# A change to a kernel

A Trainium2 kernel in raw Bass. Each change is traced through the code before it is run; then its result is given, and at the end why.

## The inputs

From the reference program:

~~~python
D_MODEL = 1024
BATCH = 1
SEQ = 256
DEPTH = 2
EPS = 1e-6
D_FF = 2816
CONV_WIDTH = 4
D_RG = D_MODEL // 2
RG_BLOCKS = 8
RG_C = 8.0
ML_HEADS = 4
D_ML = D_MODEL // 2
ML_HEAD_DIM = D_ML // ML_HEADS
ML_CHUNK = 128
D_AB_IN = 2 * D_RG + 4 * D_ML + 2 * ML_HEADS
NSA_HEADS = 16
NSA_GROUPS = 4
NSA_HEAD_DIM = 64
NSA_KV = NSA_GROUPS * NSA_HEAD_DIM
NSA_WIDTH = NSA_HEADS * NSA_HEAD_DIM
CMP_BLOCK = 32
CMP_STRIDE = 16
CMP_HIDDEN = 256
SEL_BLOCK = 64
SEL_TOPN = 8
WINDOW = 256
NSA_QBLOCK = 64
NSA_BRANCHES = 3
D_NSA_IN = NSA_WIDTH + 6 * NSA_KV + NSA_BRANCHES * NSA_HEADS
FORCED_SCORE = 1e6
N_EVEN = (DEPTH + 1) // 2
N_ODD = DEPTH // 2
DEPTH_2 = 1
CTX_LEN = 256
GRID_W = 64
POOL_WINDOWS = (2, 4, 8, 16)
POOL_WIDTH = D_MODEL // 2
POOL_GROUP = POOL_WIDTH // len(POOL_WINDOWS)
RET_HEADS = 4
RET_DK = 128
RET_DV = 256
RET_CHUNK = 128
ROPE_BASE = 10000.0
QK_WIDTH = RET_HEADS * RET_DK
V_WIDTH = RET_HEADS * RET_DV
OFF_POOL = 0
OFF_Q = OFF_POOL + POOL_WIDTH
def setup_inputs(seed=0):
    out = dict(first_inputs(seed))
    for name, value in second_inputs(seed + 1).items():
        if name != "x":
            out[name + "_2"] = value
    return out
def setup_inputs(seed=0):
    import zlib
    import numpy as np
    out = dict(_drawn_inputs(seed))
    spreads = {}
    factors = {'rg_b_r': 27.541,
     'rg_b_i': 8.0,
     'ml_conv_b': 5.144,
     'ml_b_i': 64.0,
     'nsa_pe_k': 8.0,
     'nsa_k_b1': 39.263,
     'nsa_v_b1': 7.943,
     'nsa_b_gate': 4.309,
     'norm_mix_g_2': 7.103,
     'norm_ffn_g_2': 36.376,
     'pool_scale_2': 3.134,
     'ret_norm_g_2': 24.036,
     'final_g_2': 7.757}
    for name, (base, spread) in spreads.items():
        noise = np.random.default_rng([zlib.crc32(name.encode()), seed]).standard_normal(out[name].shape)
        drawn = base * np.exp(spread * noise) if base else spread * noise
        out[name] = __import__('jax').numpy.asarray(drawn.astype(out[name].dtype))
    for name, factor in factors.items():
        out[name] = (out[name] * factor).astype(out[name].dtype)
    return out
~~~

## The kernel

This version passes the check below. Parts that the changes do not touch are left out, as marked.

~~~python
import concourse.bass as bass
from concourse import mybir
import numpy as np
from contextlib import ExitStack
F32 = mybir.dt.float32
F32R = mybir.dt.float32r
U32 = mybir.dt.uint32
ALU = mybir.AluOpType
ACT = mybir.ActivationFunctionType
AX = mybir.AxisListType
P = 128
T = 256
TT = T // P
D = 1024
KD = D // P
# ... lines 16 to 42 left out
        self.sem, self.base = sem, 0
    def at(self, n):
        return self.sem, n + self.base
# ... lines 46 to 54 left out
        self.nc, self.tag, self.at, self.end = nc, tag, start, end
    def __call__(self, name, cols, parts=P, dt=F32):
# ... lines 57 to 67 left out
class Kernel:
# ... lines 69 to 81 left out
        self.ident = keep("ident", P)
        self.gains = keep("gains", 8 * KD).rearrange("p (n k) -> p n k", n=8)
        self.stat = keep("stat", 64)
        self.modT = keep("modT", 48 * 2).rearrange("p (c s) -> p c s", s=2)
# ... lines 86 to 110 left out
    def counters(self, *names):
        return [self.counter(n) for n in names]
# ... lines 113 to 115 left out
        at = (n - self.first) % RAW * TILE
        return self.raw[:, at:at + TILE]
    def parts(self, n):
        at = (n - self.first) % SPLIT * TILE
# ... lines 120 to 130 left out
    def make_high(self, act, n, loop=0):
# ... lines 132 to 137 left out
        self.nc.scalar.activation(self.parts(n)[0], self.raw_slot(n), ACT.Copy).then_inc(self.high_done.sem, 1)
# ... lines 139 to 185 left out
    def product(self, out, stationary, moving, start, stop):
        (sh, sl), (mh, ml) = stationary, moving
        mm = self.nc.tensor.matmul
        mm(out, sh, mh, start=start, stop=False)
        mm(out, sh, ml, start=False, stop=False)
        return mm(out, sl, mh, start=False, stop=stop)
    def highs_from_psum(self, act, b0, out, filled, made, scale=None, bias=None):
        s_ = self.nc.scalar
# ... lines 194 to 209 left out
        v_ = self.nc.vector
# ... lines 211 to 221 left out
    def norm_parts(self, src, outT, scale, bias, tag, work):
        nc, stat, ps = self.nc, self.stat, self.psum
        ss, rstd = stat[:, 0:TT], stat[:, TT:2 * TT]
        xs, split = work, isinstance(outT, tuple)
        squared, mean, root, scaled, turned, high, evac = self.counters(
            "nrm_squared", "nrm_mean", "nrm_root", "nrm_scaled", "nrm_turned", "nrm_high", "nrm_low")
        def on_act(act):
# ... lines 229 to 236 left out
            for k in (2, 3, 6, 7):
                act.wait_ge(*turned.at(k // 2 + 1))
# ... lines 239 to 241 left out
        def on_dve(dve):
# ... lines 243 to 253 left out
            for k in (0, 1, 4, 5):
                dve.wait_ge(*turned.at(k // 2 + 1))
# ... lines 256 to 261 left out
        def on_pe(pe):
            pe.wait_ge(*scaled.at(TT))
            for b in range(KD // 2):
# ... lines 265 to 268 left out
                last.then_inc(turned.sem, 1)
# ... lines 270 to 280 left out
    def start(self):
        nc = self.nc
        (here,) = self.counters("start_loaded")
        with nc.Block() as block:
            @block.sync
            def _(sp):
                sp.dma_start(self.x, self.dram["x"].rearrange("(t p) d -> p t d", p=P)).then_inc(here.sem, 16)
                sp.dma_start(self.ident, self.dram["ident"]).then_inc(here.sem, 16)
# ... lines 289 to 299 left out
    def ffn(self, g0, gain):
        nc, ps = self.nc, self.psum
        work = self.arena(f"ffn{g0}")
# ... lines 303 to 308 left out
        silu = self.counters("ffn_silu0", "ffn_silu1")
        made = self.counters("ffn_h0", "ffn_h1")
        turned = self.counters("ffn_turned0", "ffn_turned1")
# ... lines 312 to 319 left out
        with nc.Block() as block:
# ... lines 321 to 327 left out
            def _(pe):
# ... lines 329 to 340 left out
                def turn(i, loop):
                    for t in range(TT):
# ... lines 343 to 346 left out
                        last.then_inc(turned[t].sem, 1)
# ... lines 348 to 378 left out
            def _(act):
                norm_act(act)
                def step(i, loop=0, tiles=0):
# ... lines 382 to 386 left out
                    for t in range(TT):
                        if i:
                            act.wait_ge(*made[t].at(loop * 2 + i))
                        nc.scalar.activation(sg[t], bank(i, t)[:, 0:256], ACT.Silu).then_inc(silu[t].sem, 1)
# ... lines 391 to 401 left out
            def _(dve):
                norm_dve(dve)
                def step(i, loop=0):
                    for t in range(TT):
                        dve.wait_ge(*silu[t].at(loop + (i + 1)))
                        if i:
                            dve.wait_ge(*turned[t].at(loop + i))
# ... lines 409 to 412 left out
                    for t in range(TT):
                        dve.wait_ge(*turned[t].at(loop + (i + 1)))
# ... lines 415 to 447 left out
    def ring_tile(self, pe, g0, t):
        if g0 + t not in self.waited:
            self.waited.add(g0 + t)
            self.need(pe, g0 + t)
        return self.raw_slot(g0 + t)
    def mm(self, out, lhsT, rhs, start, stop):
        ins = self.nc.tensor.matmul(out, lhsT, rhs, start=start, stop=stop)
        if self.owed:
            self.owed -= 1
            ins.then_inc(self.released.sem, 1)
        return ins
    def give_back(self, t):
        self.owed += 1
    def flush(self, pe, done):
        pe.wait_ge(*done)
        while self.owed:
            self.owed -= 1
            pe.sem_inc(self.released.sem, 1)
# ... lines 466 to 487 left out
    def ab(self):
        nc, ps, G = self.nc, self.psum, G_AB
        v_, s_ = nc.vector, nc.scalar
        self.begin_stage()
        work = self.arena("ab", whole=True)
# ... lines 493 to 516 left out
        small, done, freed, conv, z = self.counters("ab_small", "ab_done", "ab_freed", "ab_conv", "ab_padded")
        norm_act, norm_dve, norm_pe, norm_end = self.norm_parts(
            self.x, self.xw, self.gains[:, 1, :], None, "ab", xs)
        with nc.Block() as block:
            @block.sync
            def _(sp):
                for dst, name in ((taps.rearrange("p m k -> p (m k)"), "ab_taps"), (cols.rearrange("p n c -> p (n c)"), "ab_cols"),
                                  (wif.rearrange("p k f -> p (k f)"), "ab_if"), (bif, "ab_b"),
                                  (mask, "ab_mask"), (sel, "ab_sel")):
                    sp.dma_start(dst, self.dram[name]).then_inc(small.sem, 16)
# ... lines 527 to 535 left out
            def _(pe):
# ... lines 537 to 552 left out
                pe.wait_ge(*small.at(96))
# ... lines 554 to 559 left out
            def _(act):
# ... lines 561 to 576 left out
                act.wait_ge(*small.at(96))
# ... lines 578 to 583 left out
            def _(dve):
                norm_dve(dve)
                link = Chain(dve, self.dve_chain)
                dve.wait_ge(*small.at(96))
# ... lines 588 to 609 left out
        r1, r3, r4, turned, colsr, mrow, sdone, e1, e2, pready, pv, hn, n1, n2, n3, turn2, yb = self.counters(
# ... lines 611 to 613 left out
        with nc.Block() as block:
# ... lines 615 to 621 left out
            def _(pe):
# ... lines 623 to 643 left out
                last.then_inc(turned.sem, 1)
# ... lines 645 to 666 left out
            def _(act):
# ... lines 668 to 684 left out
                act.wait_ge(*turned.at(1))
# ... lines 686 to 693 left out
                for h in range(4):
                    act.wait_ge(*pv.at(h + 1))
                    s_.activation(Hn[:, :, h, :], ps[h % 2][:, :].rearrange("p (t n) -> p t n", t=2)[:, :, 0:129],
                                  ACT.Copy).then_inc(hn.sem, 1)
# ... lines 698 to 784 left out
        nc, ps = self.nc, self.psum
# ... lines 786 to 814 left out
        work = self.arena(name)
# ... lines 816 to 846 left out
    def nsa(self):
        nc, ps, G = self.nc, self.psum, G_NSA
        v_, s_ = nc.vector, nc.scalar
        self.begin_stage()
        SC = NSA_DH ** -0.5
        work = self.arena("nsa", whole=True)
# ... lines 853 to 882 left out
        small, done, fa, fd, z, gsum = self.counters("nsa_small", "nsa_done", "nsa_freed_act", "nsa_freed_dve",
# ... lines 884 to 887 left out
        with nc.Block() as block:
            @block.sync
            def _(sp):
                for dst, name in ((w2.rearrange("p k n -> p (k n)"), "nsa_w2"), (pe_, "nsa_pe"), (b1, "nsa_b1"),
# ... lines 892 to 894 left out
                    sp.dma_start(dst, self.dram[name]).then_inc(small.sem, 16)
                sp.dma_start(gb, self.dram["nsa_gb"].partition_broadcast(P).rearrange("p a d -> p (a d)")).then_inc(small.sem, 16)
                self.loads(sp, G + 12)
            @block.gpsimd
            def _(pool):
                self.make_lows(pool, G + 12)
                g_ = nc.gpsimd
                g_.memset(causal[:, P:T], 0.0).then_inc(z.sem, 1)
                for i in range(2):
                    g_.memset(X[i][:, 4, :], 0.0).then_inc(z.sem, 1)
                    g_.memset(hid[i].rearrange("p c g n -> p (c g n)"), 0.0).then_inc(z.sem, 1)
                g_.memset(kcT, 0.0).then_inc(z.sem, 1)
            @block.tensor
            def _(pe):
                norm_pe(pe)
                for n in range(UNITS):
# ... lines 911 to 923 left out
                    else:
                        pe.wait_ge(*small.at(16 * 9))
# ... lines 926 to 943 left out
            def _(act):
                norm_act(act)
                for n in range(0, 22, 2):
                    act.wait_ge(*done.at(n + 1))
                    unit(n, lambda o, i: s_.activation(o, i, ACT.Copy))[-1].then_inc(fa.sem, 1)
# ... lines 949 to 952 left out
            def _(dve):
# ... lines 954 to 957 left out
                dve.wait_ge(*small.at(16 * 9))
                dve.wait_ge(*done.at(23))
                v_.tensor_tensor(gates.rearrange("p t h b -> p t (h b)"),
                                 ps[2][:, 0:96].rearrange("p (t n) -> p t n", t=TT),
                                 gb.unsqueeze(1).to_broadcast([P, TT, 48]), ALU.add).then_inc(gsum.sem, 1)
# ... lines 963 to 977 left out
        with nc.Block() as block:
# ... lines 979 to 985 left out
            def _(pe):
# ... lines 987 to 1003 left out
                for a in range(2):
                    for hc in range(2):
                        last = self.mm(ps[7][:, a * 64:(a + 1) * 64], hidR[:, a, hc, :], w2[:, hc, 128:192], hc == 0, hc == 1)
                last.then_inc(c4.sem, 1)
                pe.wait_ge(*kready.at(1))
                for t in range(TT):
                    for g in range(4):
                        b = ps[4 + g % 2]
                        lo = 64 * (g % 2)
                        for r in range(4):
                            at = t * P + (g // 2) * 64 + r * 16
                            last = self.mm(b[:, at:at + 16], qT[lo:lo + 64, 4 * (g // 2) + r, t * P:(t + 1) * P],
# ... lines 1016 to 1018 left out
                for t in range(TT):
                    for a in range(2):
                        n = 2 * t + a
                        last = nc.tensor.transpose(ps[6][:, n * P:(n + 1) * P],
                                                   Sc[:, t, 8 * a:8 * a + 8, :].rearrange("p h n -> p (h n)"), self.ident)
# ... lines 1024 to 1026 left out
                for t in range(TT):
                    for a in range(2):
                        n = 2 * t + a
                        last = self.mm(ps[n][:, :], cPT[:, n * P:(n + 1) * P], Vbd[:, a, :, :].rearrange("p h d -> p (h d)"),
                                       True, True)
                last.then_inc(cdone.sem, 1)
                self.flush(pe, cdone.at(1))
            @block.scalar
            def _(act):
# ... lines 1036 to 1043 left out
                s_.activation(kcT, ps[6][:, 0:64], ACT.Copy).then_inc(kready.sem, 1)
                act.wait_ge(*c4.at(1))
                s_.activation(R.rearrange("p a d -> p (a d)"), ps[7][:, 0:128], ACT.Copy).then_inc(rready.sem, 1)
# ... lines 1047 to 1050 left out
                s_.activation(cPT, ps[6][:, :], ACT.Copy).then_inc(cpte.sem, 1)
            @block.vector
            def _(dve):
                link = Chain(dve, self.dve_chain)
                for i in range(2):
                    dve.wait_ge(*hdone.at(i + 1))
                    v_.tensor_tensor(bcol[:, 2 * i:2 * i + 2].unsqueeze(2),
                                     ps[4 + i][:, 0:256].rearrange("p (c n) -> p c n", c=2)[:, :, 60:61],
                                     b1[:, 2 * i:2 * i + 2].unsqueeze(2), ALU.add).then_inc(hb.sem, 1)
                dve.wait_ge(*hready.at(2))
                for a in range(2):
                    for hc in range(2):
                        for g in range(2):
                            last = v_.tensor_copy(hidR[:, a, hc, g * 64:(g + 1) * 64].rearrange("p (r n) -> p r n", r=4),
                                                  hid[1][:, hc, 2 * a + g, :].unsqueeze(1).to_broadcast([P, 4, 16]))
                last.then_inc(repl.sem, 1)
                dve.wait_ge(*rready.at(1))
                for a in range(2):
                    v_.tensor_tensor(Vbd[:, a, :, :], R[:, a, :].unsqueeze(1).to_broadcast([P, 8, 64]),
                                     blocks.unsqueeze(2).to_broadcast([P, 8, 64]), ALU.mult).then_inc(vbd.sem, 1)
                dve.wait_ge(*cscore.at(1))
                mx, sm, co = cs[:, 0:32], cs[:, 32:64], cs[:, 64:96]
                for t in range(TT):
                    for b in range(2):
                        o = Sc[:, t, :, :].rearrange("p (a b r) n -> p a b r n", a=2, b=2)[:, :, b, :, :]
                        i_ = ps[4 + b][:, t * P:(t + 1) * P].rearrange("p (a r n) -> p a r n", a=2, r=4)
                        for a in range(2):
                            last = v_.tensor_tensor(o[:, a], i_[:, a], cm[:, t, :].unsqueeze(1).to_broadcast([P, 4, 16]), ALU.mult)
                link(last)
                for t in range(TT):
                    last = v_.tensor_tensor(Sc[:, t, :, :], Sc[:, t, :, :],
                                            cneg[:, t, :].unsqueeze(1).to_broadcast([P, 16, 16]), ALU.add)
# ... lines 1083 to 1085 left out
                v_.tensor_tensor(flat, flat, mx.unsqueeze(2).to_broadcast([P, 32, 16]), ALU.subtract).then_inc(mxs.sem, 1)
# ... lines 1087 to 1091 left out
                for t in range(TT):
                    last = v_.tensor_tensor(Sc[:, t, :, :], Sc[:, t, :, :],
                                            cm[:, t, :].unsqueeze(1).to_broadcast([P, 16, 16]), ALU.mult)
                link(last)
                v_.tensor_tensor(flat, flat, co.unsqueeze(2).to_broadcast([P, 32, 16]), ALU.mult).then_inc(csum.sem, 1)
# ... lines 1097 to 1102 left out
        sco, sadd, smax, sexp, scoef, sscale, stn, spt, spv, ofin = self.counters(
            "at_scores", "at_masked", "at_max", "at_exp", "at_coef", "at_scaled", "at_turned", "at_PT", "at_pv", "at_o")
        oT_done, oT_ev = self.counters("at_oT", "at_oTs")
        with nc.Block() as block:
# ... lines 1107 to 1110 left out
            def _(pe):
# ... lines 1112 to 1119 left out
                def turn(n):
# ... lines 1121 to 1124 left out
                    for j in range(3):
                        last = nc.tensor.transpose(ps[6 + b][:, j * P:(j + 1) * P], SB[n % 4][:, j * P:(j + 1) * P], self.ident)
# ... lines 1127 to 1148 left out
                for k in range(KD):
                    for t in range(TT):
                        last = nc.tensor.transpose(ps[4 + k // 2][:, (k % 2) * T + t * P:(k % 2) * T + (t + 1) * P],
                                                   xs[:, t, k * P:(k + 1) * P], self.ident)
# ... lines 1153 to 1155 left out
            def _(act):
                def pt(n):
# ... lines 1158 to 1160 left out
                    s_.activation(PT[n % 4], ps[6 + units[n][2]][:, 0:384], ACT.Copy).then_inc(spt.sem, 1)
# ... lines 1162 to 1172 left out
                for k in (2, 3, 6, 7):
                    act.wait_ge(*oT_done.at(k // 2 + 1))
                    s_.activation(self.xw[:, k, :], ps[4 + k // 2][:, (k % 2) * T:(k % 2 + 1) * T], ACT.Copy).then_inc(oT_ev.sem, 1)
# ... lines 1176 to 1218 left out
        v_ = self.nc.vector
# ... lines 1220 to 1228 left out
    def gate_row(self, part, banks):
        for k in range(KD):
            last = self.nc.tensor.matmul(self.psum[banks[k // 4]][:, (k % 4) * P:(k % 4 + 1) * P],
                                         self.modT[:, 8 * part + k, 0:1].to_broadcast([P, P]), self.ident,
                                         start=True, stop=True)
        return last
    def second(self):
        nc, ps, G = self.nc, self.psum, G_SECOND
        v_, s_ = nc.vector, nc.scalar
        self.begin_stage()
        KS = RET_DK ** -0.5
        work = self.arena("mix2", whole=True)
# ... lines 1241 to 1244 left out
        gp = work("gp", TT * 1024).rearrange("p (t n) -> p t n", t=TT)
        gr = work("gr", TT * 1024).rearrange("p (t n) -> p t n", t=TT)
        vc = work("vc", TT * 1024).rearrange("p (t n) -> p t n", t=TT)
        kc = work("kc", TT * 512).rearrange("p (t n) -> p t n", t=TT)
        pn = work("pn", TT * 512).rearrange("p (t n) -> p t n", t=TT)
        cond = work("cond", 16).rearrange("p (k s) -> p k s", s=2)
        adab = work("adab", 48)
        rope = work("rope", 256).rearrange("p (s t n) -> p s t n", s=2, t=TT)
        pscale = work("pscale", 4)
        rnorm = work("rnorm", 8)
# ... lines 1255 to 1260 stand in the diff
        hcT = Rh.rearrange("p (k t) -> p k t", k=KD)
        with nc.Block() as block:
            @block.sync
            def _(sp):
                for dst, name in ((cond.rearrange("p k s -> p (k s)"), "cond"), (adab, "ada_b"),
                                  (rope.rearrange("p s t n -> p (s t n)"), "rope"), (pscale, "pool_scale"),
                                  (rnorm, "ret_norm"), (rcol.rearrange("p t s -> p (t s)"), "ret_col")):
                    sp.dma_start(dst, self.dram[name]).then_inc(small.sem, 16)
                sp.dma_start(lg, self.dram["decay"].partition_broadcast(P).rearrange("p a d -> p (a d)")).then_inc(small.sem, 16)
                sp.dma_start(ctx_in, self.dram["ctx"].rearrange("(t p) d -> p t d", p=P)).then_inc(small.sem, 16)
                self.loads(sp, G + 24)
            @block.gpsimd
            def _(pool):
                self.make_lows(pool, G + 24)
            @block.scalar
            def _(act):
                act.wait_ge(*small.at(16 * 8))
                c2 = cond.rearrange("p k s -> p (k s)")
# ... lines 1279 to 1296 stand in the diff
                dve.wait_ge(*small.at(16 * 8))
                y, mx, s1, s2, q_ = (tiny[:, 8 * i:8 * i + 8] for i in range(5))
                link(v_.tensor_scalar(mx, lg, -1.0, 0.0, ALU.mult, ALU.max))
                link(v_.tensor_scalar(s1, lg, 0.0, None, ALU.max))
                v_.scalar_tensor_tensor(y, s1, -1.0, mx, ALU.mult, ALU.subtract).then_inc(sfirst.sem, 1)
# ... lines 1302 to 1314 stand in the diff
        with nc.Block() as block:
            block.sync(lambda sp: self.loads(sp, G + 24))
            block.gpsimd(lambda pool: self.make_lows(pool, G + 24))
            block.scalar(nact)
            block.vector(ndve)
            block.tensor(npe)
        nend()
        nact, ndve, npe, nend = self.norm_parts(self.x, self.xw, self.gA[:, 0, :], self.modT[:, 0:8, 0], "mixx",
                                                R2.rearrange("p (t d) -> p t d", t=TT))
        units = [(b, c, t) for b in range(11) for c in ((0, 1) if b in (2, 3, 4) else (0,)) for t in range(TT)]
        NU = len(units)
        done, freed = self.counters("s2_done", "s2_freed")
        with nc.Block() as block:
# ... lines 1328 to 1334 left out
            def _(pe):
                npe(pe)
                for n, (b, c, t) in enumerate(units):
# ... lines 1338 to 1340 left out
                    if n + 1 == NU or units[n + 1][0] != b:
                        self.give_back(24 + 2 * b)
                        self.give_back(25 + 2 * b)
                self.flush(pe, done.at(NU))
            @block.scalar
            def _(act):
                nact(act)
                for n, (b, c, t) in enumerate(units):
                    act.wait_ge(*done.at(n + 1))
                    src, half = ps[n % 4][:, :], slice(((b + 1) % 2) * 512, ((b + 1) % 2) * 512 + 512)
                    if b == 0:
                        ins = s_.activation(pn[:, t, :], src, ACT.Copy)
                    elif b == 1:
                        ins = s_.activation(qkn[:, t, 0:512], src, ACT.Copy)
                    elif b == 2:
                        ins = s_.activation(kc[:, t, :] if c else qkn[:, t, 512:], src, ACT.Copy, scale=KS)
                    elif b < 5:
                        ins = s_.activation((vc if c else vn)[:, t, half], src, ACT.Copy)
# ... lines 1359 to 1373 left out
        here, p1, p2, p3, p4, p5 = self.counters("pl_here", "pl_d", "pl_ds", "pl_m", "pl_ms", "pl_out")
# ... lines 1375 to 1379 left out
        with nc.Block() as block:
# ... lines 1381 to 1388 left out
            def _(pe):
                pe.wait_ge(*here.at(16))
                for g in range(4):
                    for s in range(TT):
                        last = self.mm(ps[g // 2][:, (g % 2) * T:(g % 2 + 1) * T], pn[:, s, g * P:(g + 1) * P],
                                       band[:, g, s, :], s == 0, s == 1)
                last.then_inc(p1.sem, 1)
                w = self.ring_tile(pe, G, 46)
                pe.wait_ge(*p2.at(1))
                for g in range(4):
                    last = self.mm(ps[2 + g // 2][:, (g % 2) * T:(g % 2 + 1) * T], w[:, g * P:(g + 1) * P], dT[:, g, :], True, True)
                last.then_inc(p3.sem, 1)
                self.give_back(46)
                pe.wait_ge(*p4.at(4))
                self.rows_product(pe, G, 47, mT, 4, (4, 5, 6, 7), p5)
                self.flush(pe, p5.at(1))
            @block.scalar
            def _(act):
                act.wait_ge(*p1.at(1))
                for b in range(2):
                    ins = s_.activation(dT[:, 2 * b:2 * b + 2, :], ps[b][:, :].rearrange("p (g t) -> p g t", g=2), ACT.Copy)
                ins.then_inc(p2.sem, 1)
                act.wait_ge(*p3.at(1))
                for g in range(4):
                    s_.activation(mT[:, g, :], ps[2 + g // 2][:, (g % 2) * T:(g % 2 + 1) * T], ACT.Copy,
                                  scale=pscale[:, g:g + 1]).then_inc(p4.sem, 1)
            @block.vector
            def _(dve):
                link = Chain(dve, self.dve_chain)
                for t in range(TT):
                    cos, sin = (rope[:, s, t, :].unsqueeze(1).to_broadcast([P, 8, 64]) for s in range(2))
# ... lines 1420 to 1437 left out
        c1, c2_, c3_, c4_, c5_, c6_ = self.counters("cx_w", "cx_kw", "cx_S", "cx_Ss", "cx_turned", "cx_qk")
        with nc.Block() as block:
# ... lines 1440 to 1442 left out
            def _(act):
# ... lines 1444 to 1447 left out
                for n in range(2):
                    act.wait_ge(*c5_.at(n + 1))
                    for b in range(2):
                        s_.activation(qkT[:, 4 * n + 2 * b:4 * n + 2 * b + 2, :],
                                      ps[4 + 2 * n + b][:, :].rearrange("p (h t) -> p h t", h=2), ACT.Copy).then_inc(c6_.sem, 1)
                act.wait_ge(*c3_.at(1))
                for b in range(4):
                    s_.activation(S[:, b // 2, 2 * (b % 2):2 * (b % 2) + 2, :], ps[b][:, :].rearrange("p (h e) -> p h e", h=2),
                                  ACT.Copy).then_inc(c4_.sem, 1)
# ... lines 1457 to 1465 left out
            def _(pe):
                for n in range(2):
                    for h in range(4):
                        for t in range(TT):
                            last = nc.tensor.transpose(ps[4 + 2 * n + h // 2][:, (h % 2) * T + t * P:(h % 2) * T + (t + 1) * P],
                                                       qkn[:, t, n * 512 + h * P:n * 512 + (h + 1) * P], self.ident)
# ... lines 1472 to 1488 left out
        d1, d2, d3, d4, sc_, pt_, y_, ye, v1_, v2_, tn, te = self.counters(
            "rt_exp", "rt_D", "rt_dec", "rt_qd", "rt_scores", "rt_P", "rt_y", "rt_ys", "rt_var", "rt_root", "rt_turned", "rt_rT")
        here2, yn = self.counters("rt_here", "rt_yn")
        rT = self.xw
        with nc.Block() as block:
# ... lines 1494 to 1502 left out
            def _(act):
# ... lines 1504 to 1511 left out
                for h in range(4):
                    act.wait_ge(*y_.at(h + 1))
                    s_.activation(yv[:, :, h, :], ps[2 + h % 2][:, :].rearrange("p (t e) -> p t e", t=TT), ACT.Copy).then_inc(ye.sem, 1)
                act.wait_ge(*v1_.at(1))
                s_.activation(mv[:, :, 1], mv[:, :, 1], ACT.Sqrt).then_inc(v2_.sem, 1)
                for k in (2, 3, 6, 7):
                    act.wait_ge(*tn.at(k // 2 + 1))
                    s_.activation(rT[:, k, :], ps[4 + k // 2][:, (k % 2) * T:(k % 2 + 1) * T], ACT.Copy,
# ... lines 1520 to 1558 left out
            def _(pe):
# ... lines 1560 to 1582 left out
                for k in range(KD):
                    for t in range(TT):
                        last = nc.tensor.transpose(ps[4 + k // 2][:, (k % 2) * T + t * P:(k % 2) * T + (t + 1) * P],
                                                   vc[:, t, k * P:(k + 1) * P], self.ident)
# ... lines 1587 to 1591 left out
        o1, o2, o3, o4, o5, o6, o7 = self.counters("mo_ret", "mo_merged", "mo_turned", "mo_mT", "mo_g1", "mo_g1s", "mo_out")
        g1 = R0[:, 0:1024]
        mgT = Rh.rearrange("p (k t) -> p k t", k=KD)
        with nc.Block() as block:
# ... lines 1596 to 1598 left out
            def _(pe):
# ... lines 1600 to 1603 left out
                for k in range(KD):
                    for t in range(TT):
                        last = nc.tensor.transpose(ps[4 + k // 2][:, (k % 2) * T + t * P:(k % 2) * T + (t + 1) * P],
                                                   gp[:, t, k * P:(k + 1) * P], self.ident)
# ... lines 1608 to 1611 left out
                self.flush(pe, o7.at(1))
            @block.scalar
            def _(act):
                act.wait_ge(*o5.at(1))
                for b in range(2):
                    s_.activation(g1[:, b * 512:(b + 1) * 512], ps[4 + b][:, :], ACT.Copy).then_inc(o6.sem, 1)
                for k in (2, 3, 6, 7):
                    act.wait_ge(*o3.at(k // 2 + 1))
                    s_.activation(mgT[:, k, :], ps[4 + k // 2][:, (k % 2) * T:(k % 2 + 1) * T], ACT.Copy).then_inc(o4.sem, 1)
# ... lines 1621 to 1640 left out
    def peer(self):
        nc, ps, G = self.nc, self.psum, G_SECOND
        v_, s_, g_ = nc.vector, nc.scalar, nc.gpsimd
# ... lines 1644 to 1659 left out
        iota = Arena(nc, "peerI", *ga_at)("iota", P)
        stay = Arena(nc, "peerP", *parts_at)
        GT, I1T, I2T = (stay(n, T) for n in ("GT", "I1T", "I2T"))
        O1 = stay("O1", 8 * P).rearrange("p (q n) -> p q n", q=8)
        O2 = stay("O2", 8 * P).rearrange("p (q n) -> p q n", q=8)
# ... lines 1665 to 1675 left out
        done, freed, here, sdone, sfree, xhigh, xlow = self.counters("pr_done", "pr_freed", "pr_here", "pr_scores", "pr_sfreed",
                                                                "pr_xhigh", "pr_xlow")
        nact, ndve, npe, nend = self.norm_parts(self.x, xw, self.gA[:, 2, :], self.modT[:, 24:32, 0], "peer", xs)
        with nc.Block() as block:
            @block.sync
            def _(sp):
                sp.dma_start(iota, self.dram["iota"]).then_inc(here.sem, 16)
# ... lines 1683 to 1688 left out
            def _(pe):
                npe(pe)
                for n in range(16):
                    if n >= 4:
                        pe.wait_ge(*freed.at(n - 3))
                    self.stationary_cols(ps[n % 4][:, 0:T], self.ring_tile(pe, G, 57 + n // 2), n % 2, xw
                                         ).then_inc(done.sem, 1)
                    if n % 2:
                        self.give_back(57 + n // 2)
                pe.wait_ge(*freed.at(16))
                keys = self.ring_tile(pe, G, 65)
                for t in range(TT):
                    for b in range(4):
                        if t:
                            pe.wait_ge(*sfree.at(b + 1))
                        for j in range(4):
                            c = 4 * b + j
                            last = self.mm(ps[4 + b][:, j * P:(j + 1) * P], qT[:, c, t * P:(t + 1) * P],
                                           keys[:, c * P:(c + 1) * P], True, True)
                        last.then_inc(sdone.sem, 1)
                self.give_back(65)
                self.flush(pe, sdone.at(8))
            @block.scalar
            def _(act):
                nact(act)
                act.wait_ge(self.counters("nrm_low")[0].sem, self.counters("nrm_low")[0].base + KD)
                s_.activation(self.xT[0], xw, ACT.Copy).then_inc(xhigh.sem, 1)
                for n in range(16):
                    act.wait_ge(*done.at(n + 1))
                    s_.activation(qT[:, n, :], ps[n % 4][:, 0:T], ACT.Copy).then_inc(freed.sem, 1)
                for t in range(TT):
                    for b in range(4):
                        act.wait_ge(*sdone.at(4 * t + b + 1))
                        s_.activation(sc[:, 16 * t + 4 * b:16 * t + 4 * b + 4, :], ps[4 + b][:, :].rearrange("p (r n) -> p r n", r=4),
                                      ACT.Copy).then_inc(sfree.sem, 1)
# ... lines 1724 to 1732 left out
        uloaded = self.counters("ex_u_loaded0", "ex_u_loaded1")
        vloaded = self.counters("ex_v_loaded0", "ex_v_loaded1")
        experts = self.dram["experts"]
        tk1, tk2, tk3, tk4 = self.counters("tk_sub", "tk_exp", "tk_ready", "tk_turned")
        (tk5,) = self.counters("tk_T")
# ... lines 1738 to 1740 left out
        with nc.Block() as block:
# ... lines 1742 to 1747 left out
            def _(dve):
# ... lines 1749 to 1767 left out
                for t in range(TT):
                    last = v_.tensor_tensor(c4[:, t].rearrange("p h (a b) -> p h a b", a=16),
                                            v4[:, t, :, 0, :].unsqueeze(3).to_broadcast([P, 8, 16, 16]),
                                            v4[:, t, :, 1, :].unsqueeze(2).to_broadcast([P, 8, 16, 16]), ALU.add)
                link(last)
                top16(16, cand, cw, best, pos)
                link(v_.tensor_tensor(val[:, 0:16, :], best, best[:, :, 0:1].to_broadcast([P, 16, 16]), ALU.subtract))
# ... lines 1775 to 1784 left out
                jot = iota[:, 0:16].unsqueeze(1).unsqueeze(1).to_broadcast([P, 16, 16, 16])
                for part, (which, out) in enumerate(((hf_, xs[:, 0, 0:256]), (lf_, xs[:, 0, 256:512]))):
                    link(v_.tensor_tensor(eq, which.unsqueeze(3).to_broadcast([P, 16, 16, 16]), jot, ALU.is_equal))
                    link(v_.tensor_tensor(eq, eq, id2[:, :, part, :].unsqueeze(2).to_broadcast([P, 16, 16, 16]), ALU.mult))
# ... lines 1789 to 1792 left out
                v_.tensor_tensor(val[:, 0:16, :], val[:, 0:16, :], sm.unsqueeze(2).to_broadcast([P, 16, 16]), ALU.mult
                                 ).then_inc(tk3.sem, 1)
                dve.wait_ge(*tk4.at(1))
                for b, dst in enumerate((GT, I1T, I2T)):
# ... lines 1797 to 1803 left out
            def _(pe):
                pe.wait_ge(*tk3.at(1))
                v3 = val.rearrange("p r k -> p (r k)")
                for t in range(TT):
                    for b, src in enumerate((v3[:, t * P:(t + 1) * P], xs[:, 0, t * P:(t + 1) * P],
                                             xs[:, 0, 256 + t * P:256 + (t + 1) * P])):
                        last = nc.tensor.transpose(ps[b][:, t * P:(t + 1) * P], src, self.ident)
                last.then_inc(tk4.sem, 1)
        for s, n in ((tk1, 1), (tk2, 1), (tk3, 1), (tk4, 1), (tk5, 3)):
            s.base += n
        wo1, wo2, wmm, wev = self.counters("w_rows1", "w_rows2", "w_product", "w_written")
        QUADS = T // 4
        with nc.Block() as block:
            @block.vector
            def _(dve):
# ... lines 1819 to 1825 stand in the diff
                    last.then_inc(wo1.sem, 1)
                quad(0, 0, True)
                quad(1, 1, True)
                with dve.Fori(1, QUADS // 2) as turn:
                    for b in range(2):
                        quad(turn * 2 + b, b)
            @block.gpsimd
            def _(pool):
# ... lines 1834 to 1842 stand in the diff
            @block.tensor
            def _(pe):
                def quad(q, b, first=False):
                    pe.wait_ge(*wo1.at(q + 1))
                    pe.wait_ge(*wo2.at(q + 1))
                    if not first:
                        pe.wait_ge(*wev.at(q - 1))
                    for j in range(4):
                        last = nc.tensor.matmul(ps[b][:, j * P:(j + 1) * P], O1[:, 4 * b + j, :], O2[:, 4 * b + j, :],
                                                start=True, stop=True)
                    last.then_inc(wmm.sem, 1)
# ... lines 1854 to 1859 left out
            def _(act):
                with act.Fori(0, QUADS // 2) as turn:
                    for b in range(2):
                        act.wait_ge(*wmm.at(turn * 2 + (b + 1)))
                        s_.activation(Wt[:, bass.ds((turn * 2 + b) * 4, 4), :], ps[b][:, :].rearrange("p (t i) -> p t i", t=4),
                                      ACT.Copy).then_inc(wev.sem, 1)
        for s, n in ((wo1, QUADS), (wo2, QUADS), (wmm, QUADS), (wev, QUADS)):
            s.base += n
        xu, xd, xa, xp, xh, xg, uh, ul, vh, vl, gr, gc = self.counters(
# ... lines 1869 to 1871 left out
        with nc.Block() as block:
            @block.sync
            def _(sp):
                with sp.Fori(1, N // 2) as turn:
                    for b in range(2):
                        row = experts[bass.ds(turn * 2 + b, 1)]
# ... lines 1878 to 1909 left out
            def _(act):
                def u_high(n, b, turn):
                    act.wait_ge(*uloaded[b].at(turn * 16 + 16))
                    s_.activation(U[0][:, b, :], xraw[:, b, 0, :], ACT.Copy).then_inc(uh.sem, 1)
                def v_high(n, b, turn):
                    act.wait_ge(*vloaded[b].at(turn * 16 + 16))
                    s_.activation(V[0][:, b, :], xraw[:, b, 1, :], ACT.Copy).then_inc(vh.sem, 1)
# ... lines 1917 to 1939 left out
                for b in range(2):
                    s_.activation(g2[:, b * 512:(b + 1) * 512], ps[b][:, :], ACT.Copy).then_inc(gc.sem, 1)
            @block.gpsimd
            def _(pool):
                with pool.Fori(0, N // 2) as turn:
                    for b in range(2):
                        pool.wait_ge(*uh.at(turn * 2 + (b + 1)))
                        g_.tensor_tensor(U[1][:, b, :], xraw[:, b, 0, :], U[0][:, b, :].bitcast(F32), ALU.subtract
                                         ).then_inc(ul.sem, 1)
            @block.vector
            def _(dve):
# ... lines 1951 to 1954 left out
                def step(n, b, first=False, last=False):
                    s = ps[b][:, 0:T]
                    dve.wait_ge(*xa.at(n + 1))
                    v_.tensor_tensor(s.unsqueeze(2), s.unsqueeze(2), Wt[:, :, bass.ds(n, 1)], ALU.mult).then_inc(xp.sem, 1)
# ... lines 1959 to 2004 left out
def cols_block(w, c0, n):
    return w[:, c0:c0 + n].reshape(KD, P, n).transpose(1, 0, 2).reshape(P, KD * n)
# ... lines 2007 to 2009 left out
def tiles_of(block):
    return [block[:, i:i + TILE] for i in range(0, block.shape[1], TILE)]
def columns(v):
    return v.reshape(-1, P).T
def ffn_tiles(w_gu, w_down):
    tiles = []
    downs = rows_tiles(w_down)
    for i in range(FFN_GROUPS):
        both = np.concatenate([w_gu[:, 256 * i:256 * (i + 1)], w_gu[:, D_FF + 256 * i:D_FF + 256 * (i + 1)]], 1)
        tiles += tiles_of(cols_block(both, 0, 512))
# ... lines 2020 to 2036 left out
def layout(x, ffn1_norm, ffn1_w_gu, ffn1_w_down, mix_norm, ffn2_norm, ffn2_w_gu, ffn2_w_down, ab_w_in,
# ... lines 2038 to 2040 left out
           c_ctx_2, ada_w_2, ada_b_2, norm_mix_g_2, norm_ffn_g_2, w_in_2, pool_w_2, pool_scale_2,
# ... lines 2042 to 2045 left out
    for c in range(0, 3072, 256):
        if c < 2048:
            tiles.append(cols_block(ab, c, 256))
        elif c % 512 == 0:
            tiles += tiles_of(cols_block(ab, c, 512))
# ... lines 2051 to 2055 left out
    q = nsa[:, :1024][:, nsa_q_order()]
    n_tiles = [cols_block(q, c, 256) for c in range(0, 1024, 256)]
    n_tiles += [cols_block(part(2), 0, 256), cols_block(part(4), 0, 256)]
    for kv in (0, 1):
        w = part(kv).reshape(D, NSA_GROUPS, 1, NSA_DH)
        w = np.concatenate([w, w], 2).reshape(D, 512)
        n_tiles += [cols_block(w, 0, 256), cols_block(w, 256, 256)]
    n_tiles += tiles_of(cols_block(np.concatenate([part(3), part(5)], 1), 0, 512))
    for w1 in (nsa_k_w1[0], nsa_v_w1[0]):
        n_tiles += tiles_of(w1.reshape(16, P, 256).transpose(1, 0, 2).reshape(P, 4096))
    n_tiles += rows_tiles(nsa_w_out[0])
# ... lines 2067 to 2073 stand in the diff
    pw[:, :512] = pool_w_2[0].transpose(1, 0, 2).reshape(P, 512)
    s_tiles.append(pw)
    s_tiles += rows_tiles(pool_out_2[0]) + rows_tiles(ret_out_2[0]) + rows_tiles(w_out_2[0])
    s_tiles += [cols_block(peer_wq_2[0], c, 256) for c in range(0, 2048, 256)]
    s_tiles.append(peer_keys_2[0].transpose(3, 0, 1, 2).reshape(P, TILE))
    tiles += s_tiles
    stream = np.stack(tiles)
    assert stream.shape[0] == N_TILES, stream.shape
    u = peer_u_2[0].reshape(P, P, KD, P)
    v = peer_v_2[0].reshape(P, P, D)
    experts = np.concatenate([u.transpose(1, 3, 2, 0).reshape(P, P, D), v.transpose(1, 0, 2)], 2)
    gains = np.concatenate([columns(a) for a in (
# ... lines 2086 to 2089 left out
    taps = np.stack([columns(a) for a in [*conv_w, conv_b]], 2).reshape(P, 60)
    rgb = np.concatenate([columns(rg_b_r[0]), columns(rg_b_i[0]), columns(rg_lambda[0]), columns(ml_norm[0])], 1)
    ml_if = cols_block(ab, 3072, 8)
# ... lines 2093 to 2098 left out
    nsa_small = dict(
# ... lines 2100 to 2102 left out
        b1=np.concatenate([columns(nsa_k_b1[0]), columns(nsa_v_b1[0])], 1),
        gw=cols_block(nsa, 2560, 48), gb=nsa_b_gate[0][None])
# ... lines 2105 to 2127 left out
    iota = np.tile(np.arange(P, dtype=np.float32), (P, 1))
    return dict(
        x=x[0], stream=stream, experts=experts, ident=np.eye(P, dtype=np.float32), gains=gains,
# ... lines 2131 to 2134 left out
        cond=np.stack([columns(c_2[0]), columns(c_ctx_2)], 2).reshape(P, 16), ada_b=columns(ada_b_2[0]),
        rope=rope, band=band, pool_scale=columns(pool_scale_2[0]), decay=ret_decay_2[0].reshape(1, 8),
        ret=ret, ret_row=ret_row, ret_col=ret_col, ret_norm=columns(ret_norm_g_2[0]), iota=iota)
# ... lines 2138 to 2152 left out
~~~

## The check

Each version is built for the chip and then run in the instruction-level simulator with its race detector on. The run must end, and the outputs must be finite and agree with the reference within bounds. A version can fail by a data race, a semaphore race, a deadlock, NaN or inf, wrong values, a read of memory that it has not written, or a refusal by the build. The simulator fills memory that was never written with NaN and refuses most reads of bytes that still belong to an earlier tile. The race detector takes semaphore waits and drains, with what follows from them, as order. Queue order serves between TensorE's matmuls and transposes, except in the row-tile case below; on another engine it does not order a compute instruction's write after an earlier compute instruction's read, whatever the distance. It also counts as data races, when nothing orders them, two engines on one PSUM bank and 32-partition quadrant, reads included; two matmuls from different row tiles of one tiling mode into one bank and quadrant; and two Pool instructions in which different Q7 cores both read or both write the same 16 partitions, the cores being counted from each operand's start partition. A wait on an engine's compute instruction covers its earlier compute instructions. Most reads of SBUF or PSUM bytes last written under another tensor's name are refused, padding included.

## Change 1, to the kernel above

~~~diff
--- before.py
+++ after.py
@@ -1255,6 +1255,8 @@
         rcol = work("rcol", 4).rearrange("p (t s) -> p t s", s=2)
         lg = work("lg", 8)
         tiny = work("tiny", 5 * 8)
+        adarow = [work(f"adarow{i}", 512, parts=2) for i in range(2)]
+        rowed, turned = self.counters("s2_rowed", "s2_turned")
         wfb = work("wfb", 16).rearrange("p (s h t) -> p s h t", s=2, h=4)
         small, silu, ada, mods, sfirst, slast = self.counters("s2_small", "s2_silu", "s2_ada", "s2_mods", "s2_lgy", "s2_lg")
         ctx_in = R0.rearrange("p (t d) -> p t d", t=TT)
@@ -1279,18 +1281,34 @@
                 s_.activation(c2, c2, ACT.Silu).then_inc(silu.sem, 1)
                 act.wait_ge(*sfirst.at(1))
                 s_.activation(tiny[:, 0:8], tiny[:, 0:8], ACT.Exp).then_inc(slast.sem, 1)
+                for j in range(12):
+                    act.wait_ge(*ada.at(j + 1))
+                    if j >= 2:
+                        act.wait_ge(*turned.at(j - 1))
+                    s_.activation(adarow[j % 2], ps[j % 2][0:2, :], ACT.Copy).then_inc(rowed.sem, 1)
             @block.tensor
             def _(pe):
                 pe.wait_ge(*silu.at(1))
-                for c in range(48):
-                    w = self.ring_tile(pe, G, c // 2)
+                def columns(j):
+                    pe.wait_ge(*rowed.at(j + 1))
+                    for c in range(4):
+                        last = nc.tensor.transpose(ps[4][:, 8 * j + 2 * c:8 * j + 2 * c + 2],
+                                                   adarow[j % 2][:, c * P:(c + 1) * P], self.ident[0:2, 0:2])
+                    return last.then_inc(turned.sem, 1)
+                for j in range(12):
+                    if j >= 2:
+                        pe.wait_ge(*rowed.at(j - 1))
                     for k in range(KD):
-                        last = self.mm(ps[0][:, 2 * c:2 * c + 2], w[:, k * 256 + (c % 2) * P:k * 256 + (c % 2 + 1) * P],
-                                       cond[:, k, :], k == 0, k == KD - 1)
-                    if c % 2:
-                        self.give_back(c // 2)
-                last.then_inc(ada.sem, 1)
-                self.flush(pe, ada.at(1))
+                        w = self.ring_tile(pe, G, 2 * j + k // 4)[:, (k % 4) * 512:(k % 4 + 1) * 512]
+                        last = self.mm(ps[j % 2][0:2, :], cond[:, k, :], w, k == 0, k == KD - 1)
+                        if k == 3:
+                            self.give_back(2 * j)
+                    last.then_inc(ada.sem, 1)
+                    self.give_back(2 * j + 1)
+                    if j:
+                        columns(j - 1)
+                self.flush(pe, ada.at(12))
+                columns(11)
             @block.vector
             def _(dve):
                 link = Chain(dve, self.dve_chain)
@@ -1302,13 +1320,13 @@
                 dve.wait_ge(*slast.at(1))
                 self.softplus_tail(link, y, mx, s1, s2, q_)
                 link(v_.tensor_scalar(lg, q_, -1.0, None, ALU.mult))
-                dve.wait_ge(*ada.at(1))
-                link(v_.tensor_tensor(self.modT, ps[0][:, 0:96].rearrange("p (c s) -> p c s", s=2),
+                dve.wait_ge(*turned.at(12))
+                link(v_.tensor_tensor(self.modT, ps[4][:, 0:96].rearrange("p (c s) -> p c s", s=2),
                                       adab.unsqueeze(2).to_broadcast([P, 48, 2]), ALU.add))
                 for n, (part, s, g) in enumerate(((1, 0, 6), (1, 1, 6), (4, 0, 7))):
                     v_.scalar_tensor_tensor(self.gA[:, n, :], self.modT[:, 8 * part:8 * part + 8, s], 1.0,
                                             self.gains[:, g, :], ALU.add, ALU.mult).then_inc(mods.sem, 1)
-        for s, n in ((silu, 1), (ada, 1), (mods, 3), (sfirst, 1), (slast, 1), (small, 16 * 8)):
+        for s, n in ((silu, 1), (ada, 12), (rowed, 12), (turned, 12), (mods, 3), (sfirst, 1), (slast, 1), (small, 16 * 8)):
             s.base += n
         nact, ndve, npe, nend = self.norm_parts(ctx_in, hcT, self.gA[:, 1, :], self.modT[:, 0:8, 1], "ctx",
                                                 R1.rearrange("p (t d) -> p t d", t=TT))
@@ -1819,7 +1837,9 @@
                 def quad(q, b, first=False):
                     if not first:
                         dve.wait_ge(*wmm.at(q - 1))
-                    for j in range(4):
+                    v_.tensor_tensor(O2[:, 4 * b:4 * b + 4, :], iota.unsqueeze(1).to_broadcast([P, 4, P]),
+                                     I2T[:, bass.ds(q * 4, 4)].unsqueeze(2).to_broadcast([P, 4, P]), ALU.is_equal)
+                    for j in range(2):
                         t = q * 4 + j
                         last = v_.tensor_scalar(O1[:, 4 * b + j, :], iota, I1T[:, bass.ds(t, 1)], GT[:, bass.ds(t, 1)],
                                                 ALU.is_equal, ALU.mult)
@@ -1834,9 +1854,10 @@
                 def quad(q, b, first=False):
                     if not first:
                         pool.wait_ge(*wmm.at(q - 1))
-                    for j in range(4):
+                    for j in (2, 3):
                         t = q * 4 + j
-                        last = g_.tensor_scalar(O2[:, 4 * b + j, :], iota, I2T[:, bass.ds(t, 1)], None, ALU.is_equal)
+                        last = g_.tensor_scalar(O1[:, 4 * b + j, :], iota, I1T[:, bass.ds(t, 1)], GT[:, bass.ds(t, 1)],
+                                                ALU.is_equal, ALU.mult)
                     last.then_inc(wo2.sem, 1)
                 for q in range(QUADS):
                     quad(q, q % 2, q < 2)
@@ -2067,7 +2088,9 @@
     tiles += n_tiles
     tiles += ffn_tiles(ffn2_w_gu[1], ffn2_w_down[1])
     w = w_in_2[0]
-    s_tiles = [cols_block(ada_w_2[0], c, 256) for c in range(0, 6144, 256)]
+    s_tiles = []
+    for c in range(0, 6144, 512):
+        s_tiles += tiles_of(cols_block(ada_w_2[0], c, 512))
     for c in range(0, 5632, 512):
         s_tiles += tiles_of(cols_block(w, c, 512))
     pw = np.zeros((P, TILE), np.float32)
~~~

### Trace

1. The hunks in order.
 - Hunk 1 (second): adds `adarow`, two [2, 512] fp32 tiles in arena `mix2`, and counters `s2_rowed`, `s2_turned`.
 - Hunk 2 (ACT, PE): 12 groups into `ps[j % 2][0:2, :]`; ACT copies each to `adarow[j % 2]`; PE transposes into `ps[4]`, columns 0 to 95. Tiles G+0 to G+23.
 - Hunk 3 (DVE): `modT` is built from `ps[4]` after `turned.at(12)`; bases advance by 12.
 - Hunk 4 (peer, DVE): one `tensor_tensor` writes four slots of `O2`; only j = 0, 1 of `O1` remain.
 - Hunk 5 (peer, Pool): writes `O1` slots j = 2, 3 with two pointer scalars.
 - Hunk 6 (layout): 512-wide column blocks, each cut by `tiles_of`.

2. Layout against indexing. `cols_block(w, c, 512)` gives [128, 4096], k-major. `keys`, holding 16 blocks of 128, and the old ada blocks of 8 x 256 both put TILE at 2048. Two tiles result: k = 0 to 3 and k = 4 to 7. PE reads tile `2 * j + k // 4` at `(k % 4) * 512`. For j=0, k=5 this is tile 1, columns 512 to 1023, which is right. For j=11, k=7 it is tile 23, columns 1536 to 2047. There are 12 blocks of two, so 24 tiles as before, and the `w_in` tiles still start at 24.

3. Matmul shapes. `cond[:, k, :]` is the [128, 2] stationary operand and w the [128, 512] moving one, so the output is [2, 512] fp32, exactly one 2 KiB bank. Start comes at k=0 and stop at k=7. Transposes of another group fall only between groups and in another bank, so no `first_mm` clears an open group's bits.

4. PE/ACT handshake by hand.
 - j=0: PE fills ps[0], ada=1. j=1: PE fills ps[1], ada=2, then `columns(0)` waits rowed 1.
 - ACT at j=0 waits ada 1 and writes `adarow[0]`, rowed=1. At j=1 it waits ada 2, rowed=2.
 - PE transposes adarow[0], turned=1. At j=2 it waits `rowed.at(1)`: the copy of ps[0] is done, so the rewrite is ordered. Then ada=3, and `columns(1)` waits rowed 2.
 - ACT at j=2 waits ada 3 and `turned.at(1)`: adarow[0] has been read.
 - j=6: PE waits rowed 5, which is the copy of group 4 from ps[0]; ACT waits turned 5, which is columns(4).
 - j=11: PE waits rowed 10, gives ada=12, and `columns(10)` waits rowed 11. ACT at j=11 waits ada 12 and turned 10. After the flush, `columns(11)` waits rowed 12 and gives turned=12.
 Every wait looks back to something already reachable, so no cycle forms here.

5. Could the ACT prefix close a cycle? ACT waits `sfirst` before its loop. DVE gives that after `small` alone and then waits `slast`, which ACT gives before the loop. PE stalls at columns(0) at most. It closes.

6. Ring releases. `give_back(2 * j)` after k=3 makes owed 1. The k=4 matmul first waits for tile 2j+1, then carries the release. Does this need two tiles resident? Yes, and the later units already hold `24 + 2 * b` and `25 + 2 * b` together. `give_back(2 * j + 1)` is carried by the next group's k=0. The release on a later matmul is sound because the Trainium skill's TensorE page says MATMULs complete in program order. The k=7 matmul carries only `ada`, owed being 0 by then. At the end one release is owed, and `flush(pe, ada.at(12))` pays it. The total is 24 releases, as before.

7. Transposes. `adarow[j % 2][:, c * P:(c + 1) * P]` is [2, 128], the identity is [2, 2] and the output [128, 2]. Both inputs start at partition 0 and are fp32. All transposes use row position 0, so no different row tiles meet in ps[4]. ACT wrote partitions 0 and 1 of all 512 columns under the same tensor name. The column `8 * j + 2 * c` equals 2 * (4j + c), chunk 4j+c with s inside it; for j=11, c=3 it is 94, 95. This matches `rearrange("p (c s) -> p c s", s=2)` and `adab`.

8. PSUM sharing. ACT reads ps[0] or ps[1] while PE fills the other, and rewrites wait on `rowed`. In ps[4] only PE works until DVE passes `turned.at(12)`. Might the next block's PE overtake DVE's ps[4] read? DVE gives `mods` after a linked modT instruction, and gA and modT feed the next norm. Its first turned bank is ps[0] (`ps[4 + k // 2]` is the style elsewhere). How a Block ends is not printed, but the pool blocks likewise pass PSUM banks between engines at Block boundaries. The old ps[0] read relied on the same boundary; that alone would not prove the new one, yet norm transposes also wait on `scaled`, whose inputs are this block's results or follow it on ACT and DVE. The exact line is left out.

9. Names and bases. The nested `columns(j)` shadows the module function only inside the PE body, which never calls the other. Increments are ada 12, rowed 12 and turned 12, equal to the new bases. Two more semaphores are used; the total cannot be formed.

10. Space. Growth is 2 x 2048 bytes per partition. Lines 57 to 67 and 1241 to 1244, with the ring sizes, are left out, so no total can be formed.

11. Peer, DVE. `iota.unsqueeze(1).to_broadcast([P, 4, P])` and `I2T[:, bass.ds(q * 4, 4)].unsqueeze(2).to_broadcast([P, 4, P])` both match `O2[:, 4 * b:4 * b + 4, :]`. Slot j compares n with I2T[p, 4q+j], the old Pool value. At turn=1, b=0, q=2 this reads columns 8 to 11; the last q is 63, columns 252 to 255. A register-held slice in a `tensor_tensor` already occurs with `Wt[:, :, bass.ds(n, 1)]`. Both SBUF inputs start in quadrant 0, so the two-quadrant hang does not apply.

12. Peer ordering. Is the O2 write covered by `wo1`? It precedes the O1 instruction that carries the increment on the same engine, and a wait covers earlier ones. For q=2, DVE waits `wmm.at(1)`: quad 0 has been read by PE, so slots 0 to 3 of both tensors are free. For q=63 it waits 62, which is quad 61, also b=1. Pool waits likewise. PE waits both `wo1.at(q + 1)` and `wo2.at(q + 1)`, which cover O1 0, 1 plus O2 and O1 2, 3.

13. DVE and Pool write disjoint O1 slots: 4b, 4b+1 against 4b+2, 4b+3. Pool now reads I1T and GT. DVE wrote both in the preceding topk block, as it did I2T, which Pool already read (`for b, dst in enumerate((GT, I1T, I2T))`). All operands are in SBUF, from partition 0, so the Q7 cores keep their own partitions. The two pointer scalars are both fp32. Whether Pool accepts two pointer scalars with is_equal then mult the Trainium skill does not say; nothing printed forbids it. The arithmetic equals the DVE form.

14. Weighing. No ordering, index or count fault was found. The riskiest new access is ACT's rewrite of `adarow[j % 2]` while PE transposes; `act.wait_ge(*turned.at(j - 1))` closes it. What stays open is the 4 KiB of arena growth, the two extra semaphores and the Pool instruction form. The forecast is a pass.

Verdict before the run: it passes the check (chance of passing: 85 in 100).

### Result

The version passed the check.

## Why change 1 passed

A near version was refused by the build:

~~~text
AssertionError: tensor_tensor on nc.gpsimd: is_equal with in0 dt.float32, in1 dt.float32 and out dt.float32 has no Pool-engine datapath: with a floating-point out the Pool engine runs only pow, or add, subtract and mult on floating-point inputs (neuron-cc: NCC_IBIR766 "the Pool engine only supports pow/add/subtract/mult for float TensorTensor", or NCC_IXCG966 / NCC_IXCG083 when in0 is a 32- or 64-bit integer); use nc.vector.tensor_tensor
  line 2012, in <lambda>: ("pre_final", lambda: k.peer()), ("out", lambda: k.final_norm("final_g"))]
  line 1850, in peer: @block.gpsimd
  line 1859, in _: quad(q, q % 2, q < 2)
[cut]
~~~

From that version to this one:

~~~diff
--- before.py
+++ after.py
@@ -1838,5 +1838,7 @@
                     if not first:
                         dve.wait_ge(*wmm.at(q - 1))
-                    for j in range(4):
+                    v_.tensor_tensor(O2[:, 4 * b:4 * b + 4, :], iota.unsqueeze(1).to_broadcast([P, 4, P]),
+                                     I2T[:, bass.ds(q * 4, 4)].unsqueeze(2).to_broadcast([P, 4, P]), ALU.is_equal)
+                    for j in range(2):
                         t = q * 4 + j
                         last = v_.tensor_scalar(O1[:, 4 * b + j, :], iota, I1T[:, bass.ds(t, 1)], GT[:, bass.ds(t, 1)],
@@ -1853,6 +1855,8 @@
                     if not first:
                         pool.wait_ge(*wmm.at(q - 1))
-                    last = g_.tensor_tensor(O2[:, 4 * b:4 * b + 4, :], iota.unsqueeze(1).to_broadcast([P, 4, P]),
-                                            I2T[:, 4 * q:4 * q + 4].unsqueeze(2).to_broadcast([P, 4, P]), ALU.is_equal)
+                    for j in (2, 3):
+                        t = q * 4 + j
+                        last = g_.tensor_scalar(O1[:, 4 * b + j, :], iota, I1T[:, bass.ds(t, 1)], GT[:, bass.ds(t, 1)],
+                                                ALU.is_equal, ALU.mult)
                     last.then_inc(wo2.sem, 1)
                 for q in range(QUADS):
~~~

The place where this version could most easily have broken is the split of the one-hot work between the Vector and Pool engines. The near version left the whole `O2` comparison on Pool as `g_.tensor_tensor(O2[:, 4 * b:4 * b + 4, :], ..., ALU.is_equal)` with float operands. The build refused it: by the message, with a floating-point output a Pool `tensor_tensor` runs only pow, or add, subtract and mult on floating-point inputs. The deciding rule comes from that message.

The passing version issues the same broadcast comparison as `v_.tensor_tensor(...)`, the engine the message itself names. Pool gets `g_.tensor_scalar(..., ALU.is_equal, ALU.mult)` on `O1` slots 2 and 3. The earlier kernel already ran `is_equal` on Pool in `tensor_scalar` form, and the refusal names only `tensor_tensor`.

The move also keeps order. The `O2` write precedes the `O1` instruction that carries `wo1` on the same engine, and a wait on an instruction covers earlier ones. PE waits `wo1.at(q + 1)` and `wo2.at(q + 1)`. Both writers wait `wmm.at(q - 1)` before reusing slots: for q=2 that is value 1, quad 0 read. The engines write disjoint `O1` slots.

In the modulation hunks, `act.wait_ge(*turned.at(j - 1))` guards `adarow`, and `pe.wait_ge(*rowed.at(j - 1))` guards the two banks.

On a chip. No chip run of this version is shown, and a pass in the simulator leaves that open.

The trace in hindsight. The forecast was right. Steps 11 to 13 settle the order and slots of the engine split, and step 4 the new handshake; its values recount correctly. Step 11 did not say that the move of `is_equal` in `tensor_tensor` form to the Vector engine is what makes it legal. Step 13 left Pool's two-scalar form open; the pass settles it, as it settles the space and semaphore doubts of steps 9 and 10. Step 8 rested on left-out lines at the Block boundary, and step 2 inferred the tile width.

Step 6's "The k=7 matmul carries only `ada`, owed being 0 by then" also recounts correctly: owed is 1 after k=3 and 0 after k=4.

To carry over. When elementwise work moves between the Vector and Pool engines, check each operation in its exact instruction form: `is_equal` with a float output is refused in a Pool `tensor_tensor` but accepted in a Pool `tensor_scalar`. Then check that the semaphore of the engine now writing covers the moved write.
